# A change to a kernel

A Trainium2 kernel in Tile for eight cores. Each change is traced through the code before it is run; then its result is given, and at the end why.

## The inputs

From the reference program:

~~~python
D_MODEL = 1024
BATCH = 1
SEQ = 1024
DEPTH = 1
RET_HEADS = 8
RET_QK = 64
RET_V = 64
RET_WIDTH = RET_HEADS * RET_V
DIFF_HEADS = 4
DIFF_QK = 64
DIFF_V = 2 * DIFF_QK
DIFF_WIDTH = DIFF_HEADS * DIFF_V
MIX_WIDTH = RET_WIDTH + DIFF_WIDTH
W_RQ = RET_HEADS * RET_QK
W_RK = RET_HEADS * RET_QK
W_RV = RET_WIDTH
W_RG = RET_WIDTH
W_DQ = DIFF_HEADS * 2 * DIFF_QK
W_DK = DIFF_HEADS * 2 * DIFF_QK
W_DV = DIFF_WIDTH
IN_WIDTH = W_RQ + W_RK + W_RV + W_RG + W_DQ + W_DK + W_DV
IN_SPLITS = (W_RQ, W_RQ + W_RK, W_RQ + W_RK + W_RV, W_RQ + W_RK + W_RV + W_RG,
             W_RQ + W_RK + W_RV + W_RG + W_DQ, W_RQ + W_RK + W_RV + W_RG + W_DQ + W_DK)
CHUNK = 128
Q_BLOCK = 128
ROPE_BASE = 10000.0
SUBLN_EPS = 1e-5
LN_EPS = 1e-5
N_EXPERTS = 16
N_GROUPS = 4
EXPERTS_PER_GROUP = N_EXPERTS // N_GROUPS
TOP_K = 2
D_EXPERT = 512
ALPHA = (2 * DEPTH) ** 0.25
BETA = (8 * DEPTH) ** -0.25
N_MOD = 6
kernel_name = 'hybrid_retention_diffattn_moe_deepnorm_adaln'
~~~

The reference program's inputs, by name, type and shape, before any split over the cores:

~~~text
x: bfloat16 [1, 1024, 1024]
c: bfloat16 [1, 1024]
w_ada: bfloat16 [1, 1024, 6144]
b_ada: bfloat16 [1, 6144]
w_in: bfloat16 [1, 1024, 3584]
w_out: bfloat16 [1, 1024, 1024]
lambda_q1: bfloat16 [1, 64]
lambda_k1: bfloat16 [1, 64]
lambda_q2: bfloat16 [1, 64]
lambda_k2: bfloat16 [1, 64]
diff_subln: bfloat16 [1, 128]
ln_mix_g: bfloat16 [1, 1024]
ln_mix_b: bfloat16 [1, 1024]
ln_ffn_g: bfloat16 [1, 1024]
ln_ffn_b: bfloat16 [1, 1024]
router_w: bfloat16 [1024, 16]
router_b: bfloat16 [16]
w_gate: bfloat16 [1, 16, 1024, 512]
w_up: bfloat16 [1, 16, 1024, 512]
w_down: bfloat16 [1, 16, 512, 1024]
~~~

## The kernel

This version passes the check below. Parts that the changes do not touch are left out, as marked.

~~~python
import math
import ml_dtypes
import numpy as np
import concourse.bass as bass
import concourse.tile as tile
from concourse import mybir
BF = mybir.dt.bfloat16
F32 = mybir.dt.float32
OP = mybir.AluOpType
ACT = mybir.ActivationFunctionType
AX = mybir.AxisListType
ALL = ("core_a", "core_b", "hbm")
GROUPS = [list(range(8))]
# ... lines 14 to 16 left out
NB = 11
NA = 6
RND = 12582912.0
# ... lines 20 to 44 left out
def _consts():
    i = np.arange(128)
    ident = np.eye(128)
# ... lines 48 to 56 left out
    iota = np.broadcast_to(i[None, :], (128, 128))
# ... lines 58 to 60 left out
    thr = np.broadcast_to(thr, (128, 128))
    val = np.stack([np.broadcast_to(i[:, None], (128, 8)), np.broadcast_to(m[None, :], (128, 8)), np.ones((128, 8))], 2).reshape(128, 24)
    blki = np.broadcast_to(1.0 * np.arange(NB)[None, :], (128, NB))
    ahi = float(np.float32(ml_dtypes.bfloat16(ALPHA)))
    return np.concatenate([ident, perm, tri_ji, neg_ij, neg_ji, tri_strict, ones, iota, thr, ident * ahi, ident * (ALPHA - ahi),
                           val, blki, i[:, None] % 16], 1).astype(ml_dtypes.bfloat16)
def kernel(tc, ins, outs):
    nc = tc.nc
    out = outs[0]
    V, S, T, G = nc.vector, nc.scalar, nc.tensor, nc.gpsimd
    PSUM = bass.MemoryType.PSUM
    rope_d = nc.inline_tensor(_rope_tables(), name="rope_tables")
    const_d = nc.inline_tensor(_consts(), name="const_mats")
    with (
        tc.tile_pool(name="cst", bufs=1) as cst,
        tc.tile_pool(name="wk", bufs=2) as wk,
        tc.tile_pool(name="dr", bufs=1, space=bass.MemoryType.DRAM) as dr,
        tc.tile_pool(name="psA", bufs=2, space=PSUM) as psA,
        tc.tile_pool(name="psB", bufs=2, space=PSUM) as psB,
        tc.tile_pool(name="psC", bufs=1, space=PSUM) as psC,
    ):
        pid = nc.sync.partition_id()
        pid2 = nc.scalar.partition_id()
        xt = cst.tile([128, 1024], BF, name="xt")
        nc.sync.dma_start(out=xt[:], in_=ins["x"][0, :, :])
        c8 = cst.tile([8, 128], BF, name="c8")
        nc.scalar.dma_start(out=c8[:], in_=ins["c"][0, :].rearrange("(k p) -> k p", p=128))
        cm = cst.tile([128, CMW], BF, name="cm")
        nc.scalar.dma_start(out=cm[:, 0:128], in_=const_d[:, 0:128])
        ident, perm, tri, negij, negji, tris, onesm, iota, thr, idahi, idalo = (cm[:, 128 * a:128 * (a + 1)] for a in range(11))
        valc = cm[:, 1408:1432].rearrange("p (s c) -> p s c", c=3)
        blki = cm[:, 1432:1432 + NB]
        mod16 = cm[:, 1432 + NB:1433 + NB]
        wa1 = cst.tile([128, 8, 256], BF, name="wa1", tag="wa1")
        nc.sync.dma_start(out=wa1[:], in_=ins["w_ada"][0, :, bass.ds(pid * 256, 256)].rearrange("(k p) n -> p k n", p=128))
        ba = cst.tile([1, 768], BF, name="ba")
        nc.scalar.dma_start(out=ba[:, 0:256], in_=ins["b_ada"][0:1, bass.ds(pid2 * 256, 256)])
        nc.scalar.dma_start(out=ba[:, 256:768], in_=ins["b_ada"][0:1, bass.ds(pid2 * 512 + 2048, 512)])
        win = cst.tile([128, 8, 512], BF, name="win", tag="W8")
        w_in = ins["w_in"]
        def load_win(eng, dst, src):
            eng.dma_start(out=win[:, :, dst:dst + 64], in_=w_in[0, :, src].rearrange("(k p) n -> p k n", p=128))
        load_win(nc.sync, 128, bass.ds(pid * 64 + 2048, 64))
        load_win(nc.sync, 192, bass.ds(pid * 64 + 2560, 64))
        load_win(nc.sync, 0, bass.ds(pid * 64, 64))
        load_win(nc.sync, 64, bass.ds(pid * 64 + 512, 64))
        hd = nc.scalar.snap((pid2 // 2) * 128 + 3072)
        nc.scalar.dma_start(out=win[:, :, 384:512], in_=w_in[0, :, bass.ds(hd, 128)].rearrange("(k p) n -> p k n", p=128))
        load_win(nc.scalar, 320, bass.ds(pid2 * 64 + 1024, 64))
        load_win(nc.scalar, 256, bass.ds(pid2 * 64 + 1536, 64))
        mhalf = cst.tile([128, 8], F32, name="mhalf")
        G.memset(mhalf[:], -0.5)
        ones1b = cst.tile([1, 128], BF, name="ones1b")
        V.memset(ones1b[:], 1.0)
        def layer_norm_stats(src, name, n=128):
            st = wk.tile([128, 2, 6], F32, name=name + "_st", tag="bnst")
            for h in range(2):
                V.bn_stats(out=st[0:n, h, :], in_=src[0:n, h * 512:(h + 1) * 512])
            mv = wk.tile([128, 2], F32, name=name + "_mv", tag="bnmv")
            V.bn_aggr(out=mv[0:n, :], in_=st[0:n, :, :])
            rs = wk.tile([128, 1], F32, name=name + "_rs", tag="bnrs")
# ... lines 122 to 127 stand in the diff
                T.transpose(out=pt[:, k, :], in_=src_fn(k), identity=ident)
            S.copy(out=dst[:, 0:4, :], in_=pt[:, 0:4, :])
            V.tensor_copy(out=dst[:, 4:8, :], in_=pt[:, 4:8, :])
        mv, rs = layer_norm_stats(xt, "lnx")
        xn = wk.tile([128, 1024], BF, name="xn", tag="rowbf")
        V.tensor_scalar(out=xn[:], in0=xt[:], scalar1=mv[:, 0:1], scalar2=rs[:], op0=OP.subtract, op1=OP.mult)
        xT = cst.tile([128, 8, 128], BF, name="xT", tag="tr8")
        transpose8(lambda k: xn[:, k * 128:(k + 1) * 128], xT, "xTp")
        cT_ps = psC.tile([128, 8], BF, name="cT_ps", tag="sm")
        T.transpose(out=cT_ps[:], in_=c8[:], identity=ident[0:8, 0:8])
        cT = cst.tile([128, 8], F32, name="cT")
        V.tensor_copy(out=cT[:], in_=cT_ps[:])
        cth = cst.tile([128, 8], F32, name="cth")
        S.activation(out=cth[:], in_=cT[:], func=ACT.Tanh, scale=0.5)
        V.tensor_scalar(out=cth[:], in0=cth[:], scalar1=0.5, scalar2=0.5, op0=OP.mult, op1=OP.add)
        sc = cst.tile([128, 8], BF, name="sc")
        V.tensor_tensor(out=sc[:], in0=cT[:], in1=cth[:], op=OP.mult)
        mod1 = cst.tile([1, 256], F32, name="mod1")
        mp1 = psB.tile([1, 256], F32, name="mp1", tag="b")
        for k in range(8):
            T.matmul(out=mp1[:], lhsT=sc[:, k:k + 1], rhs=wa1[:, k, :], start=k == 0, stop=k == 7)
        V.tensor_tensor(out=mod1[:], in0=mp1[:], in1=ba[:, 0:256], op=OP.add)
# ... lines 150 to 153 left out
        wout = cst.tile([128, 8, 1024], BF, name="wout", tag="big2")
        wgu = cst.tile([128, 2, 16, 8, 64], BF, name="wgu")
        wd = cst.tile([128, 8, 1024], BF, name="wd")
# ... lines 157 to 159 left out
        with tc.collective(replica_groups=GROUPS, shared_outs=[hall[:], m1a[:]], sems=3) as cc:
            inc0 = cc.remote_dma_broadcast_einops(m1a[:], mod1[:], remote_sem=cc.sems[0], repeat="R p f -> S (R p) f")
            incs = []
            for h in range(2):
                incs.append(cc.remote_dma_broadcast_einops(
                    hall[:, :, 4 * h:4 * h + 4, :].rearrange("p r k t -> p r (k t)"),
                    xT[:, 4 * h:4 * h + 4, :].rearrange("p k t -> p (k t)"),
                    remote_sem=cc.sems[1 + h], repeat="R p f -> S p R f"))
            with tc.issue_after(cc.last_trigger.ins):
                for t in (cm[0:1, 128:129], rope[0:1, 0, 0:1], wa2[0:1, 0, 0:1]):
                    G.memset(t, 0.0)
            cc.wait_inc(cc.sems[0], inc0, acquire=[m1a[:]])
            for h in range(2):
                cc.wait_inc(cc.sems[1 + h], incs[h], acquire=[hall[:, :, 4 * h:4 * h + 4, :]])
        nc.sync.dma_start(out=wa2[:], in_=ins["w_ada"][0, :, bass.ds(pid * 512 + 2048, 512)].rearrange("(k p) n -> p k n", p=128))
        nc.sync.dma_start(out=cm[:, 128:CMW], in_=const_d[:, 128:CMW])
        nc.sync.dma_start(out=rope[:], in_=rope_d[bass.ds(pid, 1), :, :].rearrange("o p (a n) -> (o p) a n", a=2))
        subl = cst.tile([128, 1], BF, name="subl")
        rb = cst.tile([128, 16], BF, name="rb")
        rw = cst.tile([128, 8, 16], BF, name="rw")
        lq = cst.tile([128, 4, 64], BF, name="lq")
        gated = [wout[0:1, 0, 0:1], wgu[0:1, 0, 0, 0, 0:1], wgu[0:1, 1, 0, 0, 0:1], wgu[0:1, 0, 8, 0, 0:1], wgu[0:1, 1, 8, 0, 0:1], wd[0:1, 0, 0:1],
                 *(bc[nm][0:1, 0:1] for nm in bc), subl[0:1, 0:1], rb[0:1, 0:1], rw[0:1, 0, 0:1], lq[0:1, 0, 0:1]]
        def late_loads():
            nc.sync.dma_start(out=wout[:], in_=ins["w_out"][0, :, :].rearrange("(k p) n -> p k n", p=128))
            for nm in bc:
                nc.sync.dma_start(out=bc[nm][:], in_=ins[nm][0, :].partition_broadcast(128))
            nc.sync.dma_start(out=subl[:], in_=ins["diff_subln"][0, :].rearrange("(p o) -> p o", o=1))
            nc.sync.dma_start(out=rb[:], in_=ins["router_b"][:].partition_broadcast(128))
            nc.sync.dma_start(out=rw[:], in_=ins["router_w"][:, :].rearrange("(p k) n -> p k n", k=8))
            for a, nm in enumerate(("lambda_q1", "lambda_k1", "lambda_q2", "lambda_k2")):
                nc.sync.dma_start(out=lq[:, a, :], in_=ins[nm][0, :].partition_broadcast(128))
            for e in range(0, 16, 8):
                for c, nm in enumerate(("w_gate", "w_up")):
                    nc.sync.dma_start(out=wgu[:, c, e:e + 8, :, :], in_=ins[nm][0, e:e + 8, :, :].rearrange("e (p k) n -> p e k n", k=8))
            nc.sync.dma_start(out=wd[:], in_=ins["w_down"][0, :, :, :].rearrange("(j b) h n -> (b h) j n", b=2))
        id8 = cst.tile([8, 8], F32, name="id8")
        V.tensor_copy(out=id8[:], in_=ident[0:8, 0:8])
        sel8 = cst.tile([8, 8, 128], BF, name="sel8")
        V.tensor_copy(out=sel8[:], in_=id8[:].unsqueeze(2).broadcast_to([8, 8, 128]))
        mcp = psC.tile([128, 2, 8], F32, name="mcp", tag="sm")
        for b in range(2):
            T.matmul(out=mcp[:, b, :], lhsT=m1a[:, b * 128:(b + 1) * 128], rhs=id8[:], start=True, stop=True)
        mcv = mcp[:].rearrange("p b r -> p r b")
        sh1 = cst.tile([128, 8], BF, name="sh1")
        V.tensor_copy(out=sh1[:].rearrange("p (r b) -> p r b", b=2), in_=mcv[:, 0:4, :])
        sc1 = cst.tile([128, 8], F32, name="sc1")
        V.tensor_scalar(out=sc1[:].rearrange("p (r b) -> p r b", b=2), in0=mcv[:, 4:8, :], scalar1=1.0, scalar2=None, op0=OP.add)
        ws = cst.tile([128, 8, 512], BF, name="ws", tag="wsb")
        for k in range(8):
            V.tensor_scalar(out=ws[:, k, :], in0=win[:, k, :], scalar1=sc1[:, k:k + 1], scalar2=None, op0=OP.mult)
        bq_ps = psC.tile([128, 2], F32, name="bq_ps", tag="sm")
        for m in range(2):
            for k in range(8):
# ... lines 214 to 219 stand in the diff
        bv = cst.tile([1, 256], BF, name="bv")
        V.tensor_copy(out=bv[:], in_=bv_ps[:])
        bvb_ps = psC.tile([128, 256], F32, name="bvb_ps", tag="sm")
        T.matmul(out=bvb_ps[:], lhsT=ones1b[0:1, :], rhs=bv[0:1, :], start=True, stop=True)
        bvb = cst.tile([128, 256], BF, name="bvb")
        V.tensor_copy(out=bvb[:], in_=bvb_ps[:])
        E = mybir.EngineType
        man = tc.manual_schedule(engines={E.PE, E.DVE, E.Activation})
        man.__enter__()
        att = cst.tile([65, 4, 1024], BF, name="att", tag="f8")
        dqT, dkT, rqT, rkT = att[:, 0, :], att[:, 1, :], att[0:64, 2, :], att[0:64, 3, :]
        V.memset(dkT[64:65, :], 1.0)
# ... lines 232 to 234 left out
        rg = cst.tile([128, 8, 64], F32, name="rg")
        rgt = cst.tile([128, 8, 64], F32, name="rgt")
# ... lines 237 to 239 left out
        r1, r2 = rot[:, 0, :], rot[:, 1, :]
        sndR = cst.tile([128, 8, 64], BF, name="sndR")
        sndD = cst.tile([128, 8, 128], BF, name="sndD")
        HC = [slice(0, 512), slice(512, 1024)]
        def proj_qk(m):
            p = psA.tile([128, 1024], F32, name="pqk", tag="a")
            for kk in range(0, 8, 4):
                for h in range(2):
                    for k in range(kk, kk + 4):
                        T.matmul(out=p[:, HC[h]], lhsT=ws[:, k, m * 128:(m + 1) * 128],
                                 rhs=hall[:, 4 * h:4 * h + 4, k, :], start=k == 0, stop=k == 7)
            return p
        def proj_v(q):
            pv = psB.tile([128, 2, 256], F32, name="pv", tag="b")
            for a in range(2):
                for k in range(8):
                    T.matmul(out=pv[:, a, :], lhsT=hall[:, 2 * q + a, k, :], rhs=ws[:, k, 256:512], start=k == 0, stop=k == 7)
            V.tensor_tensor(out=va[:, 2 * q:2 * q + 2, 0:192], in0=pv[:, :, 64:256], in1=bvb[:, 64:256].unsqueeze(1).broadcast_to([128, 2, 192]), op=OP.add)
            V.tensor_tensor(out=rg[:, 2 * q:2 * q + 2, :], in0=pv[:, :, 0:64], in1=bvb[:, 0:64].unsqueeze(1).broadcast_to([128, 2, 64]), op=OP.add)
            S.activation(out=rgt[:, 2 * q:2 * q + 2, :], in_=rg[:, 2 * q:2 * q + 2, :], func=ACT.Tanh, scale=0.5)
        def scores(n):
            L = (n + 1) * 128
            sp = psA.tile([128, 1024], F32, name="sp", tag="a") if n > 3 else psB.tile([128, 512], F32, name="spb", tag="b")
            for c0 in range(0, L, 512):
                c1 = min(L, c0 + 512)
                last = c1 == L
                T.matmul(out=sp[:, c0:c1], lhsT=dqT[0:64, n * 128:L], rhs=dkT[0:64, c0:c1], start=True, stop=not last)
                if last:
                    T.matmul(out=sp[:, L - 128:L], lhsT=ident, rhs=negij, start=False, stop=True)
            V.tensor_reduce(out=mx[:, n:n + 1], in_=sp[:, 0:L], axis=AX.X, op=OP.max)
        def max_row(q):
            mrow = psC.tile([1, 256], F32, name="mrow", tag="sm")
            for a in range(2):
                T.matmul(out=mrow[0:1, a * 128:(a + 1) * 128], lhsT=mx[:, 2 * q + a:2 * q + a + 1], rhs=ident, start=True, stop=True)
            S.mul(out=dqT[64:65, q * 256:(q + 1) * 256], in_=mrow[0:1, :], mul=-1.0)
        def probs(n):
            L = (n + 1) * 128
            st = psA.tile([128, 1024], F32, name="stp", tag="a")
            for j in range(n + 1):
                T.matmul(out=st[:, j * 128:(j + 1) * 128], lhsT=dkT[:, j * 128:(j + 1) * 128], rhs=dqT[:, n * 128:L], start=True, stop=j < n)
            T.matmul(out=st[:, n * 128:L], lhsT=ident, rhs=negji, start=False, stop=True)
            S.activation(out=PT[:, n, 0:L], in_=st[:, 0:L], func=ACT.Exp)
        def weigh(n):
            po = psB.tile([128, 129], F32, name="po", tag="b")
            for j in range(n + 1):
                T.matmul(out=po[:], lhsT=PT[:, n, j * 128:(j + 1) * 128], rhs=va[:, j, 64:193], start=j == 0, stop=j == n)
            ri = wk.tile([128, 1], F32, name="ri", tag="ri")
            V.reciprocal(out=ri[:], in_=po[:, 128:129])
            V.tensor_scalar(out=sndD[:, n, :], in0=po[:, 0:128], scalar1=ri[:], scalar2=None, op0=OP.mult)
        pB = proj_qk(1)
        for h in range(2):
            V.tensor_scalar(out=dqT[0:64, HC[h]], in0=pB[0:64, HC[h]], scalar1=bq[0:64, 1:2], scalar2=0.125, op0=OP.add, op1=OP.mult)
            S.activation(out=dkT[0:64, HC[h]], in_=pB[64:128, HC[h]], func=ACT.Identity, bias=bq[64:128, 1:2])
        mod2 = cst.tile([1, 512], BF, name="mod2")
        mp2 = psC.tile([1, 512], F32, name="mp2", tag="sm")
        for k in range(8):
            T.matmul(out=mp2[:], lhsT=sc[:, k:k + 1], rhs=wa2[:, k, :], start=k == 0, stop=k == 7)
        V.tensor_tensor(out=mod2[:], in0=mp2[:], in1=ba[:, 256:768], op=OP.add)
        m2a = cst.tile([8, 512], BF, name="m2a")
        with tc.collective(replica_groups=GROUPS, shared_outs=[m2a[:]], sems=1) as cc:
            inc = cc.remote_dma_broadcast_einops(m2a[:], mod2[:], remote_sem=cc.sems[0], repeat="R p f -> S (R p) f")
            with tc.issue_after(cc.last_trigger.ins):
                for t in gated:
                    G.memset(t, 0.0)
            cc.wait_inc(cc.sems[0], inc, acquire=[m2a[:]])
        late_loads()
        pA = proj_qk(0)
        S.activation(out=qk[:], in_=pA[:], func=ACT.Identity, bias=bq[:, 0:1])
# ... lines 308 to 323 stand in the diff
        def mod_rows(a):
            for h in range(2):
                mb = psC.tile([128, 512], F32, name="mb", tag=("sm", "tr")[h])
# ... lines 327 to 350 stand in the diff
                T.matmul(out=st_ps[:, n, :], lhsT=kt[:, m, :], rhs=va[:, m, 0:64], start=m == 0, stop=m == n)
        stt = cst.tile([64, 7, 64], BF, name="stt")
        S.copy(out=stt[:], in_=st_ps[:])
        sm = cst.tile([128, 8, 128], BF, name="smask")
        for q in range(2):
            sps = psB.tile([128, 4, 128], F32, name="sps", tag="b")
            for a in range(4):
# ... lines 358 to 375 stand in the diff
        V.tensor_scalar(out=rs_[:], in0=rs_[:], scalar1=1.0 / 64, scalar2=None, op0=OP.mult)
        rc = cst.tile([128, 8, 64], F32, name="rc", tag="f2a")
        V.tensor_tensor(out=rc[:], in0=ro[:], in1=rs_[:].unsqueeze(2).broadcast_to([128, 8, 64]), op=OP.subtract)
        weigh(2)
        probs(4)
        rq2 = cst.tile([128, 8, 64], F32, name="rq2", tag="f2b")
        S.activation(out=rq2[:], in_=rc[:], func=ACT.Square)
        weigh(3)
        probs(5)
        rv_ = wk.tile([128, 8], F32, name="rvar", tag="rvar")
        V.tensor_reduce(out=rv_[:], in_=rq2[:], axis=AX.X, op=OP.add)
        V.tensor_scalar(out=rv_[:], in0=rv_[:], scalar1=1.0 / 64, scalar2=EPS, op0=OP.mult, op1=OP.add)
        G.tensor_tensor(out=rv_[:], in0=rv_[:], in1=mhalf[:, 0:8], op=OP.pow)
        weigh(4)
        V.tensor_tensor(out=rc[:], in0=rc[:], in1=rv_[:].unsqueeze(2).broadcast_to([128, 8, 64]), op=OP.mult)
        V.tensor_tensor(out=sndR[:], in0=rc[:], in1=rg[:], op=OP.mult)
        probs(6)
        weigh(5)
        probs(7)
        weigh(6)
        weigh(7)
# ... lines 397 to 399 left out
        with tc.collective(replica_groups=GROUPS, shared_outs=[rcvR[:], rcvD[:]], sems=2) as cc:
            inc = cc.remote_dma_broadcast_einops(rcvR[:], sndR[:], remote_sem=cc.sems[1], rearrange="R p S f -> S p R f")
            inc2 = cc.remote_dma_broadcast_einops(rcvD[:], sndD[:], remote_sem=cc.sems[0], rearrange="R p S f -> S p R f")
            cc.wait_inc(cc.sems[1], inc, acquire=[rcvR[:]])
            cc.wait_inc(cc.sems[0], inc2, acquire=[rcvD[:]])
        lp = wk.tile([128, 2, 64], F32, name="lp", tag="lp")
        V.tensor_tensor(out=lp[:], in0=lq[:, 0:4:2, :], in1=lq[:, 1:4:2, :], op=OP.mult)
        ls = wk.tile([128, 2], F32, name="ls", tag="ls")
        V.tensor_reduce(out=ls[:], in_=lp[:], axis=AX.X, op=OP.add)
        S.activation(out=ls[:], in_=ls[:], func=ACT.Exp)
        nlam = cst.tile([128, 1], F32, name="nlam")
        V.tensor_tensor(out=nlam[:], in0=ls[:, 1:2], in1=ls[:, 0:1], op=OP.subtract)
        V.tensor_scalar(out=nlam[:], in0=nlam[:], scalar1=-(0.8 - 0.6), scalar2=None, op0=OP.add)
        sub8 = cst.tile([128, 1], F32, name="sub8")
        V.tensor_scalar(out=sub8[:], in0=subl[:], scalar1=0.8, scalar2=None, op0=OP.mult)
        rr = rcvD[:].rearrange("p (h c) f -> p h c f", c=2)
        df = cst.tile([128, 4, 128], F32, name="df", tag="f2a")
        V.scalar_tensor_tensor(out=df[:], in0=rr[:, :, 1, :], scalar=nlam[:], in1=rr[:, :, 0, :], op0=OP.mult, op1=OP.add)
        dsq = cst.tile([128, 4, 128], F32, name="dsq", tag="f2b")
        S.activation(out=dsq[:], in_=df[:], func=ACT.Square)
        dv_ = wk.tile([128, 4], F32, name="dvar", tag="dvar")
        V.tensor_reduce(out=dv_[:], in_=dsq[:], axis=AX.X, op=OP.add)
        V.tensor_scalar(out=dv_[:], in0=dv_[:], scalar1=1.0 / 128, scalar2=EPS, op0=OP.mult, op1=OP.add)
        G.tensor_tensor(out=dv_[:], in0=dv_[:], in1=mhalf[:, 0:4], op=OP.pow)
        dfb = cst.tile([128, 4, 128], BF, name="dfb")
        for j in range(4):
            V.tensor_scalar(out=dfb[:, j, :], in0=df[:, j, :], scalar1=dv_[:, j:j + 1], scalar2=None, op0=OP.mult)
        catT = cst.tile([128, 8, 128], BF, name="catT", tag="tr8")
        ctp = psC.tile([128, 4, 128], BF, name="ctp", tag="sm")
        for k in range(4):
            T.transpose(out=ctp[:, k, :], in_=rcvR[:, 2 * k:2 * k + 2, :].rearrange("p r f -> p (r f)"), identity=ident)
        S.copy(out=catT[:, 0:4, :], in_=ctp[:])
# ... lines 432 to 445 stand in the diff
        split = ((V, slice(0, 512)), (V, slice(512, 1024)))
        mv, rs = layer_norm_stats(pm, "ln1")
        for h in range(2):
            cs = slice(h * 512, (h + 1) * 512)
            V.scalar_tensor_tensor(out=t1[:, cs], in0=pm[:, cs], scalar=mv[:, 0:1], in1=bc["ln_mix_g"][:, cs], op0=OP.subtract, op1=OP.mult)
        for e, cs in split:
            e.scalar_tensor_tensor(out=x1[:, cs], in0=t1[:, cs], scalar=rs[:], in1=bc["ln_mix_b"][:, cs], op0=OP.mult, op1=OP.add)
        x1b = cst.tile([128, 1024], BF, name="x1b")
        S.copy(out=x1b[:], in_=x1)
        mv, rs = layer_norm_stats(x1, "ln2")
        for e, cs in split:
            e.scalar_tensor_tensor(out=t1[:, cs], in0=x1[:, cs], scalar=mv[:, 0:1], in1=modb[:, 2, cs], op0=OP.subtract, op1=OP.mult)
        for e, cs in split:
            e.scalar_tensor_tensor(out=h2[:, cs], in0=t1[:, cs], scalar=rs[:], in1=modb[:, 1, cs], op0=OP.mult, op1=OP.add)
        hd = dr.tile([1024, 1024], BF, name="h2_dram")
        with tc.collective(replica_groups=GROUPS, shared_outs=[hd[:]], sems=1) as cc:
            inc = cc.remote_dma_broadcast_einops(hd[:], h2[:], remote_sem=cc.sems[0], repeat="R p f -> S (R p) f")
            cc.wait_inc(cc.sems[0], inc, acquire=[hd[:]])
        h2T = cst.tile([128, 8, 128], BF, name="h2T", tag="tr8")
# ... lines 465 to 473 stand in the diff
        S.activation(out=pr[:].rearrange("p a b -> p (a b)"), in_=lg[:], func=ACT.Exp, bias=nm[:])
        pp = wk.tile([128, 4, 6], F32, name="pp", tag="pp")
        V.tensor_tensor(out=pp[:, :, 0:3], in0=pr[:, :, 0:3], in1=pr[:, :, 1:4], op=OP.add)
        V.tensor_tensor(out=pp[:, :, 3:5], in0=pr[:, :, 0:2], in1=pr[:, :, 2:4], op=OP.add)
        V.tensor_tensor(out=pp[:, :, 5:6], in0=pr[:, :, 0:1], in1=pr[:, :, 3:4], op=OP.add)
        gs = wk.tile([128, 8], F32, name="gs", tag="gs")
        V.memset(gs[:, 4:8], -1.0)
        V.tensor_reduce(out=gs[:, 0:4], in_=pp[:], axis=AX.X, op=OP.max)
# ... lines 482 to 487 stand in the diff
        goh = wk.tile([128, 4], F32, name="goh", tag="goh")
        V.tensor_scalar(out=goh[:], in0=iota[:, 0:4], scalar1=gf[:], scalar2=None, op0=OP.is_equal)
        meta = cst.tile([128, 8], BF, name="meta")
        V.tensor_copy(out=meta[:, 0:4], in_=goh[:])
        V.tensor_tensor(out=pr[:], in0=pr[:], in1=goh[:].unsqueeze(2).broadcast_to([128, 4, 4]), op=OP.mult)
        pl = wk.tile([128, 8], F32, name="pl", tag="pl")
        V.memset(pl[:, 4:8], -1.0)
# ... lines 495 to 503 stand in the diff
        ma = cst.tile([128, 8, 8], BF, name="ma")
        with tc.collective(replica_groups=GROUPS, shared_outs=[ma[:]], sems=1) as cc:
            inc = cc.remote_dma_broadcast_einops(ma[:], meta[:], remote_sem=cc.sems[0], repeat="R p f -> S p R f")
            cc.wait_inc(cc.sems[0], inc, acquire=[ma[:]])
        oha = ma[:, :, 0:4]
        rk = psC.tile([128, 9, 4], F32, name="rk", tag="sm")
        T.matmul(out=rk[:, 0:8, :], lhsT=tris, rhs=oha, start=True, stop=False)
        T.matmul(out=rk[:, 8, :], lhsT=onesm, rhs=ma[:, 0, 0:4], start=False, stop=False)
        for s in range(8):
            hi = 8 if s == 0 else 9
            if s + 1 < 9:
                T.matmul(out=rk[:, s + 1:hi, :], lhsT=onesm, rhs=ma[:, s, 0:4].unsqueeze(1).broadcast_to([128, hi - s - 1, 4]), start=False, stop=s == 7)
        cmpt = wk.tile([128, 4, 32], F32, name="cmpt", tag="cmpt")
        V.tensor_tensor(out=cmpt[:].rearrange("p g (h m) -> p g h m", m=8),
                        in0=rk[:, 8, :].unsqueeze(1).unsqueeze(3).broadcast_to([128, 4, 4, 8]),
                        in1=thr.rearrange("p (g h m) -> p g h m", g=4, m=8), op=OP.is_gt)
        Bg = cst.tile([128, 4], F32, name="Bg")
        V.tensor_reduce(out=Bg[:], in_=cmpt[:], axis=AX.X, op=OP.add)
        pt_ = wk.tile([128, 8, 4], F32, name="pt_", tag="pt_")
        V.scalar_tensor_tensor(out=pt_[:], in0=Bg[:].unsqueeze(1).broadcast_to([128, 8, 4]), scalar=128.0, in1=rk[:, 0:8, :], op0=OP.mult, op1=OP.add)
        V.tensor_tensor(out=pt_[:], in0=pt_[:], in1=oha, op=OP.mult)
        pos = wk.tile([128, 8], F32, name="pos", tag="pos")
# ... lines 526 to 565 stand in the diff
        xbT2 = cst.tile([128, 2, 8, 128], BF, name="xbT2", tag="rope")
        xbs, xbT, hes = [], {}, {}
        xball = cst.tile([128, 8, 1024], BF, name="xball", tag="big1")
        xd = dr.tile([1024, 1024], BF, name="x1_dram")
# ... lines 570 to 581 stand in the diff
        for b in range(NB):
            c, o = (0, b) if b < NA else (1, b - NA)
            nc.sync.dma_start(out=ixo[16 * o:16 * o + 16, c:c + 1], in_=gdr[bass.ds(pid * 16, 16), b:b + 1])
        xo0 = cst.tile([16 * NA, 1024], BF, name="xo0", tag="f2a")
        xo1 = cst.tile([16 * (NB - NA), 1024], BF, name="xo1", tag="f2b")
        G.indirect_dma_start(out=xo0[:], out_offset=None, in_=xd[:], in_offset=bass.IndirectOffsetOnAxis(ap=ixo[0:16 * NA, 0:1], axis=0), bounds_check=1023, oob_is_err=False)
        G.indirect_dma_start(out=xo1[:], out_offset=None, in_=xd[:], in_offset=bass.IndirectOffsetOnAxis(ap=ixo[0:16 * (NB - NA), 1:2], axis=0), bounds_check=1023, oob_is_err=False)
        sumsel = cst.tile([128, 8, 128], BF, name="sumsel", tag="tr8")
        m16 = cst.tile([128, 1], F32, name="m16")
        V.tensor_copy(out=m16[:], in_=mod16)
        for b in range(8):
            V.tensor_scalar(out=sumsel[:, b, :], in0=iota, scalar1=float(16 * b), scalar2=m16[:], op0=OP.subtract, op1=OP.is_equal)
        ys = [cst.tile([128, NA, 1024], BF, name="ysA", tag="big0"), cst.tile([128, NB - NA, 1024], BF, name="ysB", tag="f10")]
        rv = [cst.tile([128, NA, 1024], BF, name="rvA", tag="big2"), cst.tile([128, NB - NA, 1024], BF, name="rvB", tag="f8")]
        fo = [cst.tile([128, NA, 1024], BF, name="foA", tag="big1"), cst.tile([128, NB - NA, 1024], BF, name="foB", tag="W8")]
# ... lines 597 to 599 left out
        def send_rows(cc, i, c, lo, hi):
            return cc.remote_dma_broadcast_einops(rv[c][:, lo:hi, :], ys[c][:, lo:hi, :], remote_sem=cc.sems[i], rearrange="R (S i) b f -> S (R i) b f")
        def exchange(c, lo, hi):
            with tc.collective(replica_groups=GROUPS, shared_outs=[rv[c][:, lo:hi, :]], sems=1) as cc:
                inc = send_rows(cc, 0, c, lo, hi)
                cc.wait_inc(cc.sems[0], inc, acquire=[rv[c][:, lo:hi, :]])
        def sum_rows(c, lo, hi):
            rows = 16 * (NB - NA if c else NA)
            if lo == 0:
                pzs[c] = psA.tile([128, 1024], F32, name="pz", tag="a")
            for h in range(2):
                if lo == 0:
                    T.matmul(out=pzs[c][0:rows, HC[h]], lhsT=idahi[0:rows, 0:rows], rhs=xo[c][:, HC[h]], start=True, stop=False)
                    T.matmul(out=pzs[c][0:rows, HC[h]], lhsT=idalo[0:rows, 0:rows], rhs=xo[c][:, HC[h]], start=False, stop=False)
                for b in range(lo, hi):
                    T.matmul(out=pzs[c][0:rows, HC[h]], lhsT=sumsel[:, b, 0:rows], rhs=rv[c][:, b, HC[h]], start=False, stop=16 * b + 16 == rows)
        def last_norm(c):
            rows = 16 * (NB - NA if c else NA)
            mv, rs = layer_norm_stats(pzs[c], f"ln3{c}", rows)
            t2 = cst.tile([128, 1024], F32, name="t2", tag="wa1")
            fins[c] = wk.tile([128, 1024], BF, name="fin", tag="rowbf")
            V.scalar_tensor_tensor(out=t2[0:rows, :], in0=pzs[c][0:rows, :], scalar=mv[0:rows, 0:1], in1=bc["ln_ffn_g"][0:rows, :], op0=OP.subtract, op1=OP.mult)
            V.scalar_tensor_tensor(out=fins[c][0:rows, :], in0=t2[0:rows, :], scalar=rs[0:rows, :], in1=bc["ln_ffn_b"][0:rows, :], op0=OP.mult, op1=OP.add)
        def send_final(cc, i, c):
            rows = 16 * (NB - NA if c else NA)
            return cc.remote_dma_broadcast_einops(fo[c][:], fins[c][0:rows, :], remote_sem=cc.sems[i], repeat="R (b i) f -> S (R i) b f", sizes={"i": 16})
        def store(c, lo, hi):
            for b in range(lo, hi):
                o = c * NA + b
                st = G.indirect_dma_start(out=out[0, :, :], out_offset=bass.IndirectOffsetOnAxis(ap=sidx[:, o:o + 1], axis=0),
                                          in_=fo[c][:, b, :], in_offset=None, bounds_check=1023, oob_is_err=False)
                tc.declare_no_dep(st.ins, group="stores", reason="the slots of a block hold different tokens")
                tc.add_to_no_dep_group("stores", st.ins)
# ... lines 633 to 636 left out
        def block_GU(b):
            pg = psB.tile([128, 2, 4, 64], F32, name="pg", tag="b")
            for k in range(8):
                T.matmul(out=pg[:], lhsT=xbT[b][:, k, :], rhs=wgu[:, :, bass.ds(grp[b] * 4, 4), k, :], start=k == 0, stop=k == 7)
            sg = wk.tile([128, 4, 64], F32, name="sg", tag="sg")
            S.activation(out=sg[:], in_=pg[:, 0, :, :], func=ACT.Silu)
            he = wk.tile([128, 4, 64], BF, name="he", tag="he")
            for j in range(4):
                V.scalar_tensor_tensor(out=he[:, j, :], in0=sg[:, j, :], scalar=iv[:, 3 + j, b:b + 1], in1=pg[:, 1, j, :], op0=OP.mult, op1=OP.mult)
# ... lines 646 to 654 left out
            py = psA.tile([128, 1024], F32, name="py", tag="a")
# ... lines 656 to 665 left out
        for b in range(NB):
# ... lines 667 to 682 left out
            if b == 9:
                with tc.collective(replica_groups=GROUPS, shared_outs=[fo[0][:], rv[1][:, 0:3, :]], sems=2) as cc:
                    inc0 = send_final(cc, 0, 0)
                    inc1 = send_rows(cc, 1, 1, 0, 3)
                    cc.wait_inc(cc.sems[0], inc0, acquire=[fo[0][:]])
                    cc.wait_inc(cc.sems[1], inc1, acquire=[rv[1][:, 0:3, :]])
# ... lines 689 to 696 left out
        with tc.collective(replica_groups=GROUPS, shared_outs=[fo[1][:]], sems=1) as cc:
            inc = send_final(cc, 0, 1)
            cc.wait_inc(cc.sems[0], inc, acquire=[fo[1][:]])
        store(1, 0, NB - NA)
        man.__exit__(None, None, None)
~~~

## The check

Each version is built for the chip and then run in the instruction-level simulator with its race detector on. The run must end, and the outputs must be finite and agree with the reference within bounds. A version can fail by a data race, a semaphore race, a deadlock, NaN or inf, wrong values, a read of memory that it has not written, or a refusal by the build. The simulator fills memory that was never written with NaN and refuses most reads of bytes that still belong to an earlier tile. Tile gives a tile its slot at its first write; tiles of one tag take their slots in the order in which the code first writes them, while other ready work may be reordered; a deadlock over slots is found when the kernel is built.

## Change 1, to the kernel above

~~~diff
--- before.py
+++ after.py
@@ -122,6 +122,10 @@
             V.tensor_scalar(out=rs[0:n, :], in0=mv[0:n, 1:2], scalar1=EPS, scalar2=None, op0=OP.add)
             G.tensor_tensor(out=rs[0:n, :], in0=rs[0:n, :], in1=mhalf[0:n, 0:1], op=OP.pow)
             return mv, rs
+        def keep_warm(n):
+            w = psA.tile([128, 512], F32, name="warm", tag="a")
+            for _ in range(n):
+                T.matmul(out=w[:], lhsT=ident, rhs=xt[:, 0:512], start=True, stop=True)
         def transpose8(src_fn, dst, name):
             pt = psC.tile([128, 8, 128], BF, name=name, tag="tr")
             for k in range(8):
@@ -214,6 +218,7 @@
                 T.matmul(out=bq_ps[:, m:m + 1], lhsT=win[:, k, m * 128:(m + 1) * 128], rhs=sh1[:, k:k + 1], start=k == 0, stop=k == 7)
         bq = cst.tile([128, 2], F32, name="bq")
         V.tensor_copy(out=bq[:], in_=bq_ps[:])
+        keep_warm(7)
         bv_ps = psC.tile([1, 256], F32, name="bv_ps", tag="sm")
         for k in range(8):
             T.matmul(out=bv_ps[:], lhsT=sh1[:, k:k + 1], rhs=win[:, k, 256:512], start=k == 0, stop=k == 7)
@@ -308,16 +313,15 @@
         proj_v(0)
         scores(0)
         scores(1)
+        scores(2)
+        proj_v(1)
+        scores(3)
+        scores(4)
         pSw = psA.tile([128, 1024], F32, name="pSw", tag="a")
         for h in range(2):
             T.matmul(out=pSw[:, HC[h]], lhsT=perm, rhs=qk[:, HC[h]], start=True, stop=True)
         G.tensor_tensor(out=r1, in0=qk[:], in1=rope[:, 0, :], op=OP.mult)
         V.tensor_tensor(out=r2, in0=pSw[:], in1=rope[:, 1, :], op=OP.mult)
-        proj_v(1)
-        scores(2)
-        scores(3)
-        V.tensor_tensor(out=rkT, in0=r1[64:128, :], in1=r2[64:128, :], op=OP.add)
-        V.tensor_tensor(out=rqT, in0=r1[0:64, :], in1=r2[0:64, :], op=OP.add)
         max_row(0)
         proj_v(2)
         modb = cst.tile([128, 4, 1024], BF, name="modb", tag="W8")
@@ -327,24 +331,27 @@
                 T.matmul(out=mb[:], lhsT=sel8[:, 2 * a + h, :], rhs=m2a[:], start=True, stop=True)
                 S.activation(out=modb[:, a, HC[h]], in_=mb[:], func=ACT.Copy, bias=1.0 if a == 2 else 0.0)
         mod_rows(0)
+        scores(5)
+        proj_v(3)
+        V.tensor_tensor(out=rkT, in0=r1[64:128, :], in1=r2[64:128, :], op=OP.add)
+        V.tensor_tensor(out=rqT, in0=r1[0:64, :], in1=r2[0:64, :], op=OP.add)
+        max_row(1)
+        scores(6)
         mod_rows(3)
-        scores(4)
-        scores(5)
-        max_row(1)
+        for k in range(8):
+            (G if k < 3 else V).tensor_tensor(out=wout[:, k, :], in0=wout[:, k, :], in1=modb[:, 0, :], op=OP.mult)
+        G.tensor_scalar(out=rgt[:], in0=rgt[:], scalar1=0.5, scalar2=0.5, op0=OP.mult, op1=OP.add)
+        G.tensor_tensor(out=rg[:], in0=rg[:], in1=rgt[:], op=OP.mult)
         kt_ps = psC.tile([128, 8, 64], BF, name="kt_ps", tag="tr")
         for n in range(7):
             T.transpose(out=kt_ps[:, n, :], in_=rkT[:, n * 128:(n + 1) * 128], identity=ident[0:64, 0:64])
         kt = cst.tile([128, 7, 64], BF, name="kt")
         S.copy(out=kt[:], in_=kt_ps[:, 0:7, :])
-        for k in range(8):
-            (G if k < 3 else V).tensor_tensor(out=wout[:, k, :], in0=wout[:, k, :], in1=modb[:, 0, :], op=OP.mult)
-        proj_v(3)
+        scores(7)
+        max_row(2)
+        probs(0)
+        probs(1)
         mod_rows(1)
-        mod_rows(2)
-        G.tensor_scalar(out=rgt[:], in0=rgt[:], scalar1=0.5, scalar2=0.5, op0=OP.mult, op1=OP.add)
-        G.tensor_tensor(out=rg[:], in0=rg[:], in1=rgt[:], op=OP.mult)
-        scores(6)
-        scores(7)
         st_ps = psB.tile([64, 7, 64], F32, name="st_ps", tag="b")
         for n in range(7):
             for m in range(n + 1):
@@ -358,18 +365,16 @@
                 n = 4 * q + a
                 T.matmul(out=sps[:, a, :], lhsT=rkT[:, n * 128:(n + 1) * 128], rhs=rqT[:, n * 128:(n + 1) * 128], start=True, stop=True)
             V.tensor_tensor(out=sm[:, 4 * q:4 * q + 4, :], in0=sps[:], in1=tri.unsqueeze(1).broadcast_to([128, 4, 128]), op=OP.mult)
-        max_row(2)
         max_row(3)
-        probs(0)
-        probs(1)
+        weigh(0)
+        weigh(1)
+        mod_rows(2)
         ro = psC.tile([128, 8, 64], F32, name="ro", tag="tr")
         for n in range(8):
             T.matmul(out=ro[:, n, :], lhsT=sm[:, n, :], rhs=va[:, n, 0:64], start=True, stop=n == 0)
             if n:
                 T.matmul(out=ro[:, n, :], lhsT=rqT[:, n * 128:(n + 1) * 128], rhs=stt[:, n - 1, :], start=False, stop=True)
         probs(2)
-        weigh(0)
-        weigh(1)
         probs(3)
         rs_ = wk.tile([128, 8], F32, name="rsum", tag="rsum")
         V.tensor_reduce(out=rs_[:], in_=ro[:], axis=AX.X, op=OP.add)
@@ -432,14 +437,20 @@
         dtp = psC.tile([128, 4, 128], BF, name="dtp", tag="tr")
         for j in range(4):
             T.transpose(out=dtp[:, j, :], in_=dfb[:, j, :], identity=ident)
-        V.tensor_scalar(out=catT[:, 4:8, :], in0=dtp[:], scalar1=sub8[:], scalar2=None, op0=OP.mult)
+        last = V.tensor_scalar(out=catT[:, 4:8, :], in0=dtp[:], scalar1=sub8[:], scalar2=None, op0=OP.mult)
+        with tc.issue_after(last.ins):
+            for k in range(8):
+                V.tensor_tensor(out=wd[:, k, :], in0=wd[:, k, :], in1=modb[:, 3, :], op=OP.mult)
         pm = psA.tile([128, 1024], F32, name="pm", tag="a")
         for h in range(2):
-            cs = slice(h * 512, (h + 1) * 512)
-            T.matmul(out=pm[:, cs], lhsT=idahi, rhs=xt[:, cs], start=True, stop=False)
-            T.matmul(out=pm[:, cs], lhsT=idalo, rhs=xt[:, cs], start=False, stop=False)
-            for k in range(8):
-                T.matmul(out=pm[:, cs], lhsT=catT[:, k, :], rhs=wout[:, k, cs], start=False, stop=k == 7)
+            T.matmul(out=pm[:, HC[h]], lhsT=idahi, rhs=xt[:, HC[h]], start=True, stop=False)
+            T.matmul(out=pm[:, HC[h]], lhsT=idalo, rhs=xt[:, HC[h]], start=False, stop=False)
+        for h in range(2):
+            for k in range(4):
+                T.matmul(out=pm[:, HC[h]], lhsT=catT[:, k, :], rhs=wout[:, k, HC[h]], start=False, stop=False)
+        for h in range(2):
+            for k in range(4, 8):
+                T.matmul(out=pm[:, HC[h]], lhsT=catT[:, k, :], rhs=wout[:, k, HC[h]], start=False, stop=k == 7)
         xt1 = cst.tile([128, 2, 1024], F32, name="xt1", tag="f10")
         x1, t1 = xt1[:, 0, :], xt1[:, 1, :]
         h2 = wk.tile([128, 1024], BF, name="h2", tag="rowbf")
@@ -465,9 +476,9 @@
         transpose8(lambda k: h2[:, k:1024:8], h2T, "h2Tp")
         lg_ps = psC.tile([128, 16], F32, name="lg_ps", tag="sm")
         for k in range(8):
-            T.matmul(out=lg_ps[:], lhsT=h2T[:, k, :], rhs=rw[:, k, :], start=k == 0, stop=k == 7)
-        lg = wk.tile([128, 16], F32, name="lg", tag="lg")
-        V.tensor_tensor(out=lg[:], in0=lg_ps[:], in1=rb[:], op=OP.add)
+            T.matmul(out=lg_ps[:], lhsT=h2T[:, k, :], rhs=rw[:, k, :], start=k == 0, stop=False)
+        T.matmul(out=lg_ps[:], lhsT=ones1b[0:1, :], rhs=rb[0:1, :], start=False, stop=True)
+        lg = lg_ps
         nm = wk.tile([128, 1], F32, name="nm", tag="nm")
         V.tensor_reduce(out=nm[:], in_=lg[:], axis=AX.X, op=OP.max, negate=True)
         pr = cst.tile([128, 4, 4], F32, name="pr")
@@ -482,6 +493,8 @@
         gm = wk.tile([128, 8], F32, name="gm", tag="gm")
         V.max(out=gm[:], in_=gs[:])
         gi = wk.tile([128, 8], mybir.dt.uint32, name="gi", tag="gi")
+        den = wk.tile([128, 1], F32, name="den", tag="den")
+        V.reciprocal(out=den[:], in_=gm[:, 0:1])
         V.max_index(out=gi[:], in_max=gm[:], in_values=gs[:])
         gf = wk.tile([128, 1], F32, name="gf", tag="gf")
         V.tensor_copy(out=gf[:], in_=gi[:, 0:1])
@@ -495,9 +508,6 @@
         V.tensor_reduce(out=pl[:, 0:4], in_=pr[:].rearrange("p g j -> p j g"), axis=AX.X, op=OP.add)
         t8 = wk.tile([128, 8], F32, name="t8", tag="t8")
         V.max(out=t8[:], in_=pl[:])
-        den = wk.tile([128, 1], F32, name="den", tag="den")
-        V.tensor_tensor(out=den[:], in0=t8[:, 0:1], in1=t8[:, 1:2], op=OP.add)
-        V.reciprocal(out=den[:], in_=den[:])
         sel = wk.tile([128, 4], F32, name="sel", tag="sel")
         V.tensor_scalar(out=sel[:], in0=pl[:, 0:4], scalar1=t8[:, 1:2], scalar2=den[:], op0=OP.is_ge, op1=OP.mult)
         V.tensor_tensor(out=meta[:, 4:8], in0=sel[:], in1=pl[:, 0:4], op=OP.mult)
@@ -526,40 +536,39 @@
         V.tensor_reduce(out=pos[:], in_=pt_[:], axis=AX.X, op=OP.add)
         bk_ = wk.tile([128, 8], F32, name="bk_", tag="bk_")
         V.tensor_scalar(out=bk_[:], in0=pos[:], scalar1=1.0 / 128, scalar2=63.5 / 128, op0=OP.mult, op1=OP.subtract)
-        V.tensor_scalar(out=bk_[:], in0=bk_[:], scalar1=RND, scalar2=None, op0=OP.add)
-        V.tensor_scalar(out=bk_[:], in0=bk_[:], scalar1=RND, scalar2=None, op0=OP.subtract)
-        rr_ = wk.tile([128, 8], F32, name="rr_", tag="rr_")
+        V.tensor_scalar(out=bk_[:], in0=bk_[:], scalar1=RND, scalar2=RND, op0=OP.add, op1=OP.subtract)
+        rr_ = wk.tile([128, 8], BF, name="rr_", tag="rr_")
         V.scalar_tensor_tensor(out=rr_[:], in0=bk_[:], scalar=-128.0, in1=pos[:], op0=OP.mult, op1=OP.add)
         ohr = cst.tile([128, 8, 128], BF, name="ohr", tag="tr8")
-        for s in range(8):
-            V.tensor_scalar(out=ohr[:, s, :], in0=iota, scalar1=rr_[:, s:s + 1], scalar2=None, op0=OP.is_equal)
+        V.tensor_tensor(out=ohr[:], in0=iota.unsqueeze(1).broadcast_to([128, 8, 128]), in1=rr_[:].unsqueeze(2).broadcast_to([128, 8, 128]), op=OP.is_equal)
         boh = wk.tile([128, 8, NB], BF, name="boh", tag="boh")
         V.tensor_tensor(out=boh[:], in0=blki.unsqueeze(1).broadcast_to([128, 8, NB]), in1=bk_[:].unsqueeze(2).broadcast_to([128, 8, NB]), op=OP.is_equal)
         rB = cst.tile([128, 8, 7, NB], BF, name="rB")
         V.tensor_tensor(out=rB[:, :, 0:3, :], in0=valc.unsqueeze(3).broadcast_to([128, 8, 3, NB]), in1=boh[:].unsqueeze(2).broadcast_to([128, 8, 3, NB]), op=OP.mult)
+        ip = psC.tile([128, 3, NB], F32, name="ip", tag="sm")
+        for s in range(8):
+            T.matmul(out=ip[:], lhsT=ohr[:, s, :], rhs=rB[:, s, 0:3, :], start=s == 0, stop=s == 7)
+        iv = cst.tile([128, 7, NB], F32, name="iv")
+        V.tensor_copy(out=iv[:, 0:3, :], in_=ip[:])
+        gidx = cst.tile([128, NB], mybir.dt.uint32, name="gidx")
+        sidx = cst.tile([128, NB], mybir.dt.uint32, name="sidx")
+        V.scalar_tensor_tensor(out=gidx[:], in0=iv[:, 1, :], scalar=128.0, in1=iv[:, 0, :], op0=OP.mult, op1=OP.add)
         V.tensor_tensor(out=rB[:, :, 3:7, :], in0=ma[:, :, 4:8].unsqueeze(3).broadcast_to([128, 8, 4, NB]), in1=boh[:].unsqueeze(2).broadcast_to([128, 8, 4, NB]), op=OP.mult)
+        ig = psC.tile([128, 4, NB], F32, name="ig", tag="sm")
+        for s in range(8):
+            T.matmul(out=ig[:], lhsT=ohr[:, s, :], rhs=rB[:, s, 3:7, :], start=s == 0, stop=s == 7)
+        V.tensor_copy(out=iv[:, 3:7, :], in_=ig[:])
+        keep_warm(10)
+        tf = wk.tile([128, NB], F32, name="tf", tag="tf")
+        V.scalar_tensor_tensor(out=tf[:], in0=iv[:, 1, :], scalar=128.0, in1=iv[:, 0, :], op0=OP.mult, op1=OP.add)
+        V.tensor_scalar(out=tf[:], in0=tf[:], scalar1=4096.0, scalar2=None, op0=OP.add)
+        V.scalar_tensor_tensor(out=sidx[:], in0=iv[:, 2, :], scalar=-4096.0, in1=tf[:], op0=OP.mult, op1=OP.add)
         gb = wk.tile([1, NB, 3], F32, name="gb", tag="gb")
         V.tensor_tensor(out=gb[:], in0=blki[0:1, :].unsqueeze(2).broadcast_to([1, NB, 3]), in1=Bg[0:1, 1:4].unsqueeze(1).broadcast_to([1, NB, 3]), op=OP.is_ge)
         gbs = wk.tile([1, NB], F32, name="gbs", tag="gbs")
         V.tensor_reduce(out=gbs[:], in_=gb[:], axis=AX.X, op=OP.add)
         gbi = cst.tile([1, 12], mybir.dt.int32, name="gbi")
         V.tensor_copy(out=gbi[:, 0:NB], in_=gbs[:])
-        ip = psC.tile([128, 7, NB], F32, name="ip", tag="sm")
-        for s in range(8):
-            T.matmul(out=ip[:], lhsT=ohr[:, s, :], rhs=rB[:, s, :, :], start=s == 0, stop=s == 7)
-        iv = cst.tile([128, 7, NB], F32, name="iv")
-        V.tensor_copy(out=iv[:], in_=ip[:])
-        gidx = cst.tile([128, NB], mybir.dt.uint32, name="gidx")
-        sidx = cst.tile([128, NB], mybir.dt.uint32, name="sidx")
-        tf = wk.tile([128, NB], F32, name="tf", tag="tf")
-        V.scalar_tensor_tensor(out=tf[:], in0=iv[:, 1, :], scalar=128.0, in1=iv[:, 0, :], op0=OP.mult, op1=OP.add)
-        V.tensor_copy(out=gidx[:], in_=tf[:])
-        V.tensor_scalar(out=tf[:], in0=tf[:], scalar1=4096.0, scalar2=None, op0=OP.add)
-        V.scalar_tensor_tensor(out=tf[:], in0=iv[:, 2, :], scalar=-4096.0, in1=tf[:], op0=OP.mult, op1=OP.add)
-        last = V.tensor_copy(out=sidx[:], in_=tf[:])
-        with tc.issue_after(last.ins):
-            for k in range(8):
-                V.tensor_tensor(out=wd[:, k, :], in0=wd[:, k, :], in1=modb[:, 3, :], op=OP.mult)
         _, grp = nc.values_load_multi_w_load_instructions(
             gbi[0:1, 0:NB], engines=[mybir.EngineType.PE], min_val=0, max_val=3,
             skip_runtime_bounds_check_because="a count of three comparisons lies in 0..3")
@@ -570,12 +579,13 @@
         xbx = cst.tile([128, NB - 8, 1024], BF, name="xbx", tag="wsb")
         for b in range(NB):
             xb = xball[:, b, :] if b < 8 else xbx[:, b - 8, :]
-            G.indirect_dma_start(out=xb, out_offset=None, in_=hd[:], in_offset=bass.IndirectOffsetOnAxis(ap=gidx[:, b:b + 1], axis=0),
+            last_gather = G.indirect_dma_start(out=xb, out_offset=None, in_=hd[:], in_offset=bass.IndirectOffsetOnAxis(ap=gidx[:, b:b + 1], axis=0),
                                  bounds_check=1023, oob_is_err=False)
             xbs.append(xb)
-        with tc.collective(replica_groups=GROUPS, shared_outs=[xd[:]], sems=1) as cc:
-            inc = cc.remote_dma_broadcast_einops(xd[:], x1b[:], remote_sem=cc.sems[0], repeat="R p f -> S (R p) f")
-            cc.wait_inc(cc.sems[0], inc, acquire=[xd[:]])
+        with tc.issue_after(last_gather.ins):
+            with tc.collective(replica_groups=GROUPS, shared_outs=[xd[:]], sems=1) as cc:
+                inc = cc.remote_dma_broadcast_einops(xd[:], x1b[:], remote_sem=cc.sems[0], repeat="R p f -> S (R p) f")
+                cc.wait_inc(cc.sems[0], inc, acquire=[xd[:]])
         gdr = dr.tile([128, NB], mybir.dt.uint32, name="gidx_dram")
         nc.sync.dma_start(out=gdr[:], in_=gidx[:])
         ixo = cst.tile([128, 2], mybir.dt.uint32, name="ixo")
~~~

### Trace

1. The diff, hunk by hunk.
- `keep_warm(n)`: psA tile `warm`, tag `a`, [128,512] F32, n matmuls from `ident` and `xt`.
- Call `keep_warm(7)` after `bq`.
- Attention: `scores`, `proj_v`, `max_row`, `mod_rows`, the `rkT`/`rqT` adds, the `wout` and `rgt` products, `probs(0/1)` and `weigh(0/1)` move (tags `a`, `b`, `sm`, `tr`).
- `wd` scaling moves behind the `catT[:, 4:8]` write. The `pm` matmuls regroup.
- Router bias becomes a K=1 matmul, and `lg` is the PSUM tile.
- `den` comes from `gm[:, 0:1]`.
- RND add and subtract fuse, `rr_` becomes BF, and `ohr` is one instruction.
- `ip` is split into `ip` (3 rows) and `ig` (4 rows). `gidx`/`sidx` are written directly as uint32. `keep_warm(10)` is added.
- The `xd` collective goes inside `issue_after(last_gather.ins)`.

2. Are the warm tile's operands written and legal? `xt` is loaded at the top under its own tag and never replaced (`xt1` has tag `f10`). `ident` is `cm[:, 0:128]`, loaded by the second scalar DMA; the later `cm[:, 128:CMW]` load is disjoint. The output is 512 fp32, one bank. psA holds 2 slots of 2 banks, psB 2 banks and psC tags `sm` and `tr` 1 each: 4+2+2 = 8, unchanged. Each matmul uses `start=True`, so nothing accumulates. The writes share TensorE, where the Trainium skill (PSUM page) says matmuls complete in program order. Nothing reads `w`, so only its writers hold the slot.

3. Does each `max_row(q)` follow its maxima? `max_row(0)` follows scores 0 and 1. `max_row(1)` follows 2 and 3, which now precede `pSw`. `max_row(2)` follows 4, 5 and even 7. `max_row(3)` follows 6 and 7. `probs(0)` and `probs(1)` need `dqT[64:65, 0:256]`, written by `max_row(0)`. `probs(2)` and `probs(3)` need `max_row(1)`, `probs(4)` and `probs(5)` need `max_row(2)`, and the last two need `max_row(3)`; all stand earlier.

4. Could psA slots cycle under the manual order? Tiles run pA, sp4, pSw, sp5, sp6, sp7, st0, st1. pSw needs pA free: the `qk` activation precedes it. sp5 needs sp4's reduce, earlier on V. sp6 needs pSw free: the reader is `r2`, placed before `max_row(0)`. sp7 needs sp5's reduce. st0 needs sp6's reduce, which stands before the `wout` products. st1 needs sp7's reduce, which stands before `probs(0)`. Every releasing reader precedes the blocked PE write in code order.

5. psB: pv0, spb0, spb1, spb2, pv1, spb3, then pv2, pv3, st_ps, sps0, sps1, po0, po1. The pv readers are the two V adds inside `proj_v`, and the others are read straight after they are written. st_ps is freed by the `stt` copy before sps1 asks for its slot. The two sps tiles are freed by the `sm` products before the po tiles. No cycle forms.

6. psC `tr`: mb of rows 0, mb of rows 3, kt_ps, mb of rows 1, mb of rows 2, ro. kt_ps is freed by the `kt` copy on S, issued before mod_rows(1). mb of rows 2 is freed by its own activation before `ro`. `sm` alternates mrow and mb, each read by S in the same helper. These tags drain in order.

7. Are moved reads still after their writes? `kt_ps` transposes `rkT`, whose add now follows `proj_v(3)` and precedes them; that add needs `r1` from G and `r2` from V, both earlier. The `rgt` scaling on G now follows `proj_v(3)`, whose Tanh fills rows 6 and 7; `rg` is complete too. `wout` scaling follows `mod_rows(0)`. `weigh(0)` reads `PT[:, 0, 0:128]` and `va[:, 0]`, both written. `modb[:, 1]` and `modb[:, 2]` are first read at ln2, after both writes. PT's tag is in left-out lines; all `hall` reads by `proj_v(3)` still precede `probs(0)`, as before the change.

8. `wd` products: V waits for the `wd` load and `modb[:, 3]`. The load sits in `late_loads`, behind G's gate memsets, none of which wait for this V work. The edge from `last` goes V to V along code order. V may idle there, but it is not held for ever.

9. `pm`: each half gets its `start=True` from `idahi` in its own bank, then idalo, k 0..3, then k 4..7 with stop at 7. The second half's start clears only its own bank. All ten terms reach each half.

10. Router: `ones1b[0:1, :]` is [1,128] bf16, `rb[0:1, :]` is [1,16] bf16; K=1 adds the bias to all tokens. `lg_ps` is closed by that matmul. V reads it for `nm`; S reads it with `bias=nm[:]`, so the two reads are ordered. The next `sm` tile, `rk`, waits for S. One PSUM input per instruction is legal.

11. Does `den` change value? `pp` holds the six pair sums: three adjacent, two at distance 2, one at distance 3. Their maximum in the winning group is its two largest added. `pl` adds zeros from other groups, so `t8[0]+t8[1]` was the same number. `gm` is written before `den`, and the pad of -1 never wins.

12. Fused RND: the ALU is fp32 per stage, as the Trainium skill (VectorE page) states, so adding 12582912 rounds to an integer before the subtraction. pos = 0 gives -0.496, hence 0; pos = 127 gives 0.496, hence 0; pos = 128 gives 0.504, hence 1. `rr_` lies in 0..127, exact in bf16, and `iota` is bf16 in the same range. `ohr` compares [128,8,128] against the broadcasts, matching the old loop for s = 0, 4 and 7.

13. `ip` reads `rB[:, s, 0:3, :]`; its copy fills `iv[:, 0:3]`. `ig` shares bufs=1 tag `sm` and waits for that copy, queued on V earlier. `rB[:, :, 3:7]` is written before `ig`. `iv[:, 3:7]` then feeds `block_GU`. `gidx` = 128*row1 + row0 is an exact non-negative integer; an empty slot gives 0. `sidx` gives the token for a filled slot and 4096 for an empty one, dropped by `bounds_check=1023`. No uint32 value goes negative. `keep_warm(10)` takes a psA slot: pm's readers and the last stp's reader are already issued.

14. Could the `xd` edge deadlock? Gathers need `gidx` and `hd`; neither depends on `xd`. The edge queues the sends behind the core's own gathers, and ready signals are exempt. Readers of `xd` (`xo0`, `xo1`) come later and still follow `wait_inc`. `x1b` has its own tag. On no core does a gather wait for a peer's `xd` send.

15. Space: `lg` disappears, `rr_` halves and `tf` stays, so SBUF does not grow. `ohr` keeps tag `tr8` after `h2T`, and `sumsel` waits for the `ig` matmuls.

16. Weighing: no fault found. The riskiest new access is `ig` in the single `sm` slot behind `ip`, closed by `V.tensor_copy(out=iv[:, 0:3, :], in_=ip[:])` queued ahead of it. The remaining doubt is the direct uint32 outputs and the collective inside `issue_after`. The forecast is that the version passes.

Verdict before the run: it passes the check (chance of passing: 87 in 100).

### Result

The version passed the check.

## Why change 1 passed

A near version deadlocked:

~~~text
concourse.bass_interp.DeadlockException: Deadlock detected!
Tile modb_462 (needed by I-465, InstActivation from kernel.py::332) is waiting for a slot of tag 'W8' of pool 'cst' (bufs=1); all of that tag's slots are held by win_126.
Tile mrow_496 (needed by I-497, InstMatmult from kernel.py::278) is waiting for a slot of tag 'sm' of pool 'psC' (bufs=1); all of that tag's slots are held by mb_463.
If the tiles on a line above must be live at the same time, raise bufs= for their tag or give some of them another tag.
Core 0, ins I-468, InstActivation from kernel.py::332 deadlocked waiting for instruction I-465, InstActivation from kernel.py::332 to start in instruction I-468
[cut]
~~~

From that version to this one:

~~~diff
--- before.py
+++ after.py
@@ -126,5 +126,5 @@
             w = psA.tile([128, 512], F32, name="warm", tag="a")
             for _ in range(n):
-                T.matmul(out=w[:], lhsT=ident, rhs=win[:, 0, :], start=True, stop=True)
+                T.matmul(out=w[:], lhsT=ident, rhs=xt[:, 0:512], start=True, stop=True)
         def transpose8(src_fn, dst, name):
             pt = psC.tile([128, 8, 128], BF, name=name, tag="tr")
~~~

The easiest break was the operand of `keep_warm`. The helper is called with 7 early and with 10 after `V.tensor_copy(out=iv[:, 3:7, :], in_=ig[:])`, far past the first write of `modb`. `modb` has tag `W8` in pool `cst` (bufs=1), the tag of `win`.

In the near version the warm matmuls read `win[:, 0, :]`, so the `keep_warm(10)` matmuls kept `win` in use. `modb` could not get the slot until they ran. They stand later in the code, and their tile `warm` takes its psA slot (tag `a`) after the `probs` tiles and `pm`. The message shows both links: `modb_462` waits for `W8`, held by `win_126`, and `mrow_496` waits for `sm`, held by `mb_463`. The activation that reads that `mb` writes `modb`. Likely the blocked `mrow` is that of `max_row(1)`.

`rhs=xt[:, 0:512]` keeps it right. `xt` is allocated without a shared tag, is loaded at the start and is still read by the `pm` matmuls. The last readers of `win` then are the `ws` products and the `bq_ps` and `bv_ps` matmuls, all before `modb`.

The rule comes from the message and the stated check: a tile gets its slot at its first write, and a one-slot tag passes on only when every access to the old tile is done.

On a chip. No chip run of this version is shown, and a pass in the simulator leaves that open.

The trace in hindsight. The forecast was right. Step 2 decided it: "`xt` is loaded at the top under its own tag and never replaced". It did not name `W8` or ask what a different operand would have held, and step 16 ranked `ig` in the `sm` slot as riskier; the near run shows the operand was the sharper edge. The recounts hold: 4+2+2 = 8 banks, six pair sums, ten terms in each half of `pm`, and 63.5/128 = 0.496. Step 7 rested on left-out lines for the tag of `PT`. The result settles, for the build and simulator, the two doubts of step 16: the direct uint32 outputs and the collective inside `issue_after`.

To carry over. When filler matmuls come from a helper called at several places, take the latest call and check that no tile it reads shares a one-slot tag with a tile first written before that call.
